# A change to a kernel

A Trainium2 kernel in raw Bass. Each change is traced through the code before it is run; then its result is given, and at the end why.

## The inputs

From the reference program:

~~~python
D_MODEL = 1024
BATCH = 1
SEQ = 256
DEPTH = 2
GRID_W = 64
HEAD_DIM = 64
EPS = 1e-6
ROPE_THETA = 10000.0
Q_BLOCK = 128
NEG_INF = -1e30
NA_HEADS = 4
NA_WIN_ROWS = 8
NA_WIN_COLS = 16
GQA_Q_HEADS = 6
GQA_KV_HEADS = 2
DIL_GROUPS = ((128, 1), (512, 4), (2048, 16))
DIL_HEADS_PER_GROUP = 2
DIL_HEADS = len(DIL_GROUPS) * DIL_HEADS_PER_GROUP
QA_W = NA_HEADS * HEAD_DIM
QB_W = GQA_Q_HEADS * HEAD_DIM
QC_W = DIL_HEADS * HEAD_DIM
KA_W = NA_HEADS * HEAD_DIM
KB_W = GQA_KV_HEADS * HEAD_DIM
KC_W = DIL_HEADS * HEAD_DIM
Q_W = QA_W + QB_W + QC_W
KV_W = KA_W + KB_W + KC_W
N_BRANCHES = 3
GATE_W = N_BRANCHES * D_MODEL
IN_W = Q_W + 2 * KV_W + GATE_W
BR_A = NA_HEADS * HEAD_DIM
BR_B = GQA_Q_HEADS * HEAD_DIM
BR_C = DIL_HEADS_PER_GROUP * HEAD_DIM
BRANCH_W = BR_A + BR_B + BR_C
FFN_DIM = 2816
N_EXPERTS = 8
TOP_K = 2
EXPERT_DIM = 3584
kernel_name = 'hybrid_gated_mixer_encoder'
_drawn_inputs = setup_inputs
def setup_inputs(seed: int = 0) -> dict:
    key = jax.random.key(seed)
    ks = jax.random.split(key, 12)
    n_dense = (DEPTH + 1) // 2
    n_moe = DEPTH // 2
    f32 = jnp.float32
    nrm = jax.random.normal
    x = nrm(ks[0], (BATCH, SEQ, D_MODEL), f32)
    norm_gains = 1.0 + 0.1 * nrm(ks[1], (DEPTH, 2, D_MODEL), f32)
    w_in = nrm(ks[2], (DEPTH, D_MODEL, IN_W), f32) * D_MODEL ** -0.5
    qk_gains = 1.0 + 0.1 * nrm(ks[3], (DEPTH, 3, 2, HEAD_DIM), f32)
    na_rpb = 0.1 * nrm(ks[4], (DEPTH, NA_HEADS, 2 * NA_WIN_ROWS - 1, 2 * NA_WIN_COLS - 1), f32)
    branch_scale = jnp.concatenate([
        jnp.full((BR_A,), BR_A ** -0.5, f32),
        jnp.full((BR_B,), BR_B ** -0.5, f32),
        jnp.full((BR_C,), BR_C ** -0.5, f32)])
    w_branch = nrm(ks[5], (DEPTH, BRANCH_W, D_MODEL), f32) * branch_scale[None, :, None]
    w_out = nrm(ks[6], (DEPTH, D_MODEL, D_MODEL), f32) * D_MODEL ** -0.5
    ffn_w_gu = nrm(ks[7], (n_dense, D_MODEL, 2 * FFN_DIM), f32) * D_MODEL ** -0.5
    ffn_w_down = nrm(ks[8], (n_dense, FFN_DIM, D_MODEL), f32) * FFN_DIM ** -0.5
    moe_router = nrm(ks[9], (n_moe, D_MODEL, N_EXPERTS), f32) * D_MODEL ** -0.5
    moe_w_gu = nrm(ks[10], (n_moe, N_EXPERTS, D_MODEL, 2 * EXPERT_DIM), f32) * D_MODEL ** -0.5
    moe_w_down = nrm(ks[11], (n_moe, N_EXPERTS, EXPERT_DIM, D_MODEL), f32) * EXPERT_DIM ** -0.5
    return {'x': x, 'norm_gains': norm_gains, 'w_in': w_in, 'qk_gains': qk_gains,
            'na_rpb': na_rpb, 'w_branch': w_branch, 'w_out': w_out,
            'ffn_w_gu': ffn_w_gu, 'ffn_w_down': ffn_w_down, 'moe_router': moe_router,
            'moe_w_gu': moe_w_gu, 'moe_w_down': moe_w_down}
def setup_inputs(seed=0):
    import zlib
    import numpy as np
    out = dict(_drawn_inputs(seed))
    spreads = {}
    factors = {}
    for name, (base, spread) in spreads.items():
        noise = np.random.default_rng([zlib.crc32(name.encode()), seed]).standard_normal(out[name].shape)
        drawn = base * np.exp(spread * noise) if base else spread * noise
        out[name] = __import__('jax').numpy.asarray(drawn.astype(out[name].dtype))
    for name, factor in factors.items():
        out[name] = (out[name] * factor).astype(out[name].dtype)
    return out
~~~

## The kernel

This version passes the check below. Parts that the changes do not touch are left out, as marked.

~~~python
from contextlib import ExitStack
import numpy as np
import concourse.bass as bass
from concourse import mybir
F32 = mybir.dt.float32
F32R = mybir.dt.float32r
I32 = mybir.dt.int32
ALU = mybir.AluOpType
ACT = mybir.ActivationFunctionType
AX_X = mybir.AxisListType.X
P = 128
SEQ, D_MODEL, DEPTH = 256, 1024, 2
BLOCKS = SEQ // P
DC = D_MODEL // P
HEAD = 64
GRID_W = 64
GRID_ROWS = SEQ // GRID_W
EPS = 1e-6
SCALE = HEAD ** -0.5
# ... lines 20 to 36 left out
FFN = 2816
EXPERTS, EXPERT_DIM = 8, 3584
SLOTS = 128
ROUNDS = -(-SEQ // SLOTS)
TILE = 2048
COLS = 512
# ... lines 43 to 46 left out
FFN_COLS = 256
# ... lines 48 to 59 left out
C_IOTA8 = C_IOTA + SLOTS
C_BAND = C_IOTA8 + EXPERTS
C_MOD4 = C_BAND + BLOCKS * SEQ
C_MOD16 = C_MOD4 + 4
C_COLM = C_MOD16 + 16
C_ROPE = C_COLM + GRID_W
C_ZERO = C_ROPE + 2 * 2 * BLOCKS * HEAD
C_END = C_ZERO + D_MODEL
NO_ROW = EXPERTS * SLOTS
def softmax_units():
    v0 = 0
    units = []
    for c in range(DIL_PER_GROUP):
        tiles = [((NA_HEADS + GQA_Q) // 2 + g, Q_HEADS // 2 + (NA_HEADS + GQA_KV) // 2 + g, c)
# ... lines 74 to 101 left out
    for layer in range(DEPTH):
# ... lines 103 to 124 left out
MOE = moe_tiles()
ND = len(DENSE)
PLACE = {t: n for n, t in enumerate(DENSE)}
WIDTH = [OC * 256 if kind == "branch" else TILE for kind, _, _ in DENSE] + [TILE] * len(MOE)
MOE_PLACE = {t: j for j, t in enumerate(MOE)}
def build(nc, x_in, norm_gains, w_in, qk_gains, na_rpb, w_branch, w_out, ffn_w_gu, ffn_w_down,
# ... lines 131 to 141 left out
    with ExitStack() as ctx:
        def sb(name, cols, dt=F32, scope=ctx):
            return scope.enter_context(nc.sbuf_tensor(name, [P, cols], dt))
        def sb_split(name, cols):
            with ExitStack() as scope:
                raw = sb(name, cols, F32, scope)
            return raw, sb(name + "_lo", cols, F32R)
        def sem(name):
            return ctx.enter_context(nc.semaphore(name))
# ... lines 151 to 158 stand in the diff
        qk_gain = sb("qk_gain", 6 * HEAD)
        gain_rows = sb("gain_rows", P)
        gainT = sb("gainT", 2 * DEPTH * DC)
        router_sb = sb("router_sb", DC * EXPERTS)
        router_hi, router_lo = sb("router_hi", DC * EXPERTS, F32R), sb("router_lo", DC * EXPERTS, F32R)
        neg_half = sb("neg_half", BLOCKS * QK_HEADS)
        sumsq = sb("sumsq", 2 * BLOCKS)
        rstd = sb("rstd", BLOCKS)
        head_ss = sb("head_ss", BLOCKS * QK_HEADS)
        head_rstd = sb("head_rstd", BLOCKS * QK_HEADS)
        neg_max = sb("neg_max", NU * BLOCKS)
        exp_sum = sb("exp_sum", NU * BLOCKS)
        exp_rsum = sb("exp_rsum", NU * BLOCKS)
        route = sb("route", 11 * BLOCKS * EXPERTS)
        pick = sb("pick", 9 * BLOCKS)
# ... lines 174 to 180 stand in the diff
            qkT_area = sb("qkT_area", QK_HEADS // 2 * SEQ, F32, early)
            bias_sb = sb("bias_sb", BLOCKS * NA_HEADS * SEQ, F32, early)
            probT_area = sb("probT_area", 6 * SEQ, F32, early)
            rope_tab = sb("rope_tab", 4 * 2 * BLOCKS * HEAD, F32, early)
            gate_area = sb("gate_area", 3 * DC * SEQ, F32, early)
            score_area = sb("score_area", BLOCKS * 3 * SEQ, F32, early)
# ... lines 187 to 193 stand in the diff
        hi_slot = [w_hi[:, s * TILE:(s + 1) * TILE] for s in range(HI_RING)]
        v_sb = v_area[:, :].rearrange("p (b n) -> p b n", b=BLOCKS)
# ... lines 196 to 201 left out
        hT = [pair(a_hi, a_lo, DC * SEQ, SEQ), pair(b_hi, b_lo, DC * SEQ, SEQ)]
        oT = pair(b_hi, b_lo, OC * SEQ, SEQ)
# ... lines 204 to 210 stand in the diff
        square = [score_area[:, i * COLS:(i + 1) * COLS] for i in range(2)]
        gate_y = [a[:, 0:2 * SEQ].rearrange("p (b t) -> p b t", b=2) for a in (score_area, prob_area)]
# ... lines 213 to 245 left out
        slot_weight = cut(1)
        logitsT = weigh.rearrange("p b t -> p (b t)")[0:EXPERTS, :]
        def route_tile(i):
            return route[:, i * BLOCKS * EXPERTS:(i + 1) * BLOCKS * EXPERTS].rearrange("p (b e) -> p b e", b=BLOCKS)
        lg, eq, cand, is_first, lg2, is_second, sel, gate, rank, gate_t, rank_t = [route_tile(i) for i in range(11)]
        rank_x, gate_x = [v.rearrange("p b e -> p (b e)").rearrange("p (e b) -> p e b", b=BLOCKS) for v in (rank_t, gate_t)]
        two = 2 * BLOCKS
# ... lines 253 to 258 stand in the diff
        router_loaded, router_hi_ready, router_ready = sem("router_loaded"), sem("router_hi_ready"), sem("router_ready")
        logitsT_done, logitsT_ready = sem("logitsT_done"), sem("logitsT_ready")
# ... lines 261 to 286 left out
        choose_ready, weigh_ready, picked_done, picked_ready = (
# ... lines 288 to 293 stand in the diff
        placeT_done, placeT_ready = sem("placeT_done"), sem("placeT_ready")
        silu_done, act_ready, actT_done, actT_ready = sem("silu_done"), sem("act_ready"), sem("actT_done"), sem("actT_ready")
        y_hi_ready, y_ready, scattered = sem("y_hi_ready"), sem("y_ready"), sem("scattered")
        dve_step = sem("dve_step")
# ... lines 298 to 307 left out
            return bank[g] if s == 0 else bank[4 + 2 * (s % 2) + g]
# ... lines 309 to 314 stand in the diff
            act.wait_ge(*landed)
            if free is not None:
                act.wait_ge(w_used, free)
            nc.scalar.copy(hi_slot[n % HI_RING][:, 0:WIDTH[n]], raw[:, 0:WIDTH[n]]).then_inc(hi_ready, 1)
        def split_lo(eng, n, slot, hi_count, begun=False):
            eng.wait_ge(hi_ready, hi_count)
            cols = slice(WIDTH[n] // 2 if begun else 0, WIDTH[n])
            raw, hi, lo = [v[:, cols] for v in (raw_slot[slot], hi_slot[n % HI_RING], lo_slot[slot])]
            eng.tensor_tensor(lo, raw, hi, ALU.subtract).then_inc(lo_ready, 1)
# ... lines 324 to 356 left out
        def passes(eng, first_picks, body, next_round=None):
            def one_round(first_item):
                first = isinstance(first_item, int)
# ... lines 360 to 373 left out
        def _(sp):
            def source(kind, layer, n):
                def rows(w):
                    return w.rearrange("(c p) n -> p c n", p=P)
                if kind == "qkv":
                    col = n // 2 * COLS
# ... lines 380 to 388 left out
                col = n * FFN_COLS + (FFN if kind == "u" else 0)
                return rows(ffn_w_gu[layer])[:, :, col:col + FFN_COLS]
            for b in range(BLOCKS):
                sp.dma_start(x[:, b, :], x_in[b * P:(b + 1) * P, :]).then_inc(x_loaded[b], 16)
            sp.dma_start(cst[:, C_IDENT:C_TRI], constants[:, C_IDENT:C_TRI]).then_inc(ident_loaded, 16)
            sp.dma_start(gain_rows[0:2 * DEPTH * DC, :], norm_gains.rearrange("l k (c p) -> (l k c) p", p=P))\
                .then_inc(gains_loaded, 16)
            for n, tile in enumerate(DENSE):
                if n == 2:
# ... lines 398 to 400 left out
                    sp.dma_start(attn_cst[:, :], constants[:, C_BAND:C_ZERO]).then_inc(cst_loaded, 16)
                    sp.dma_start(cst[:, C_TRI:], constants[:, C_TRI:C_BAND]).then_inc(cst_loaded, 16)
                    sp.dma_start(router, moe_router[0].rearrange("(c p) e -> p c e", p=P)).then_inc(router_loaded, 16)
                src = source(*tile)
                dst = raw_slot[n % DENSE_RING][:, 0:int(np.prod(src.shape[1:]))]
                if n >= DENSE_RING:
                    sp.wait_ge(w_used, n - DENSE_RING + 1)
                sp.dma_start(dst.rearrange("p (c n) -> p c n", c=src.shape[1]), src)\
                    .then_inc(slot_landed[n % DENSE_RING], 16)
            def load_tile(j, e):
                kind, f, half = MOE[j]
# ... lines 412 to 414 left out
                else:
                    col = f * COLS + (EXPERT_DIM if kind == "u" else 0)
                    w = moe_w_gu[0, e].rearrange("(c p) n -> p c n", p=P)
                    src = w[:, 4 * half:4 * half + 4, col:col + COLS]
                slot = moe_slot(j)
                sp.dma_start(raw_slot[slot].rearrange("p (c n) -> p c n", c=src.shape[1]), src)\
                    .then_inc(slot_landed[slot], 16)
            def load_first(before, e):
                for j in range(MOE_RING):
# ... lines 424 to 433 stand in the diff
                    load_tile(j, e)
                    if pick_next and j == MOE_TILES // 2:
                        load_picked(item, e)
            def load_round(first_item):
# ... lines 438 to 443 stand in the diff
                if slot < DENSE_RING:
                    sp.wait_ge(w_used, ND - DENSE_RING + dense_order.index(slot) + 1)
                elif slot < DENSE_RING + attn_slots:
                    sp.wait_ge(oT_ready, DEPTH * NU)
                else:
                    sp.wait_ge(merged_ready, DEPTH * DC)
                load_tile(j, 0)
            load_round(0)
            if OVER:
                sp.wait_ge(most_ready, 1)
# ... lines 454 to 458 left out
            sp.wait_ge(x_final, 1)
            sp.dma_start(out.rearrange("(b p) n -> p b n", p=P), x).then_inc(stored, 16)
            sp.wait_ge(stored, 16)
        @block.gpsimd
        def _(pool):
            steps = [0]
            def own(ins):
                steps[0] += 1
                ins.then_inc(pool_step, 1)
                pool.wait_ge(pool_step, steps[0])
# ... lines 469 to 482 left out
            def norm_power(k):
                for b in range(BLOCKS):
                    first, second = [sumsq[:, 2 * b + half:2 * b + half + 1] for half in range(2)]
                    pool.wait_ge(sumsq_done, 2 * BLOCKS * k + 2 * b + 2)
                    own(nc.gpsimd.tensor_scalar(first, first, second, EPS, ALU.add, ALU.add))
                    nc.gpsimd.tensor_tensor(rstd[:, b:b + 1], first, neg_half[:, 0:1], ALU.pow).then_inc(rstd_ready, 1)
            def head_power(layer, n):
# ... lines 490 to 493 left out
                half = neg_half[:, 0:BLOCKS * (hi - lo)].rearrange("p (b h) -> p b h", b=BLOCKS)
                nc.gpsimd.tensor_tensor(hr[:, :, lo:hi], v, half, ALU.pow).then_inc(head_rstd_ready, 1)
# ... lines 496 to 518 left out
            def bias_mask(layer):
                pool.wait_ge(bias_loaded, 16 * BLOCKS * 2 * NA_HEADS * (layer + 1))
                v = bias_sb[:, :].rearrange("p (n c) -> p n c", c=GRID_W)
                nc.gpsimd.tensor_tensor(v, v, colmask.unsqueeze(1).broadcast_to([P, v.shape[1], GRID_W]),
                                        ALU.add).then_inc(bias_ready, 1)
            for layer in range(DEPTH):
                first = PLACE[("qkv", layer, 0)]
# ... lines 526 to 542 left out
            for b in range(BLOCKS):
                nc.gpsimd.tensor_tensor(h[:, b, :], h[:, b, :], gain_row, ALU.mult).then_inc(h_scaled, 1)
# ... lines 545 to 548 left out
            own(nc.gpsimd.tensor_tensor(row_at, row_at, ranks, ALU.add))
            own(nc.gpsimd.tensor_scalar(rank, ranks, float(SLOTS), 2.0 * NO_ROW, ALU.is_ge, ALU.mult))
            own(nc.gpsimd.tensor_tensor(row_at, row_at, rank, ALU.add))
            for k, onehot in enumerate((is_first, is_second)):
                own(nc.gpsimd.tensor_tensor(row_of[:, k], row_at, onehot, ALU.mult))
            for n in (EXPERTS // 2, EXPERTS // 4, 1):
                v = row_of.rearrange("p k b e -> p (k b) e")
# ... lines 556 to 561 stand in the diff
                for b in range(BLOCKS):
# ... lines 563 to 568 stand in the diff
            split = Splitter(act, "hi")
            def norm_squares(k):
                for b in range(BLOCKS):
                    if k == 0:
                        act.wait_ge(x_loaded[b], 16)
                    for half in range(2):
                        if k:
                            act.wait_ge(x_ready, 4 * (k - 1) + 2 * b + half + 1)
                            act.wait_ge(rstd_ready, BLOCKS * k)
                        cols = slice(half * 512, (half + 1) * 512)
                        nc.scalar.activation(h[:, b, cols], x[:, b, cols], ACT.Square, scale=D_MODEL ** -0.5,
                                             accum_out=sumsq[:, 2 * b + half:2 * b + half + 1]).then_inc(sumsq_done, 1)
            def hT_hi(k):
                for c in range(DC):
# ... lines 583 to 588 left out
                    nc.scalar.activation(hT[k % 2][0][:, c, :], bank[4 + c % 4][:, c // 4 * SEQ:(c // 4 + 1) * SEQ],
                                         ACT.Copy, scale=gains[:, k, c:c + 1]).then_inc(hT_hi_ready, 1)
            def qkv_out(layer):
                for i in range(QKV_TILES):
# ... lines 593 to 606 left out
                    if 0 < width < COLS:
                        nc.scalar.copy(qk_sb[:, b, n * COLS:QK_W], bank[i % 4][:, 0:width])
                        nc.scalar.copy(v_sb[:, b, 0:COLS - width], bank[i % 4][:, width:]).then_inc(qkv_copied, 1)
                    elif width:
                        nc.scalar.copy(qk_sb[:, b, n * COLS:(n + 1) * COLS], bank[i % 4][:, :]).then_inc(qkv_copied, 1)
# ... lines 612 to 620 left out
            def exponents(layer, u):
# ... lines 622 to 624 left out
                for b in range(BLOCKS):
                    if kind == "B":
                        s = next(i for i, t in enumerate(SCORE_TILES) if t == (u, 0))
                        src, scale = bank[s % 3][:, b * SEQ:(b + 1) * SEQ], SCALE
                    else:
                        src, scale = score_area[:, b * n:(b + 1) * n], 1.0
# ... lines 631 to 642 left out
            def oT_hi_part(layer, u):
                rows, chunk = o_place(u)
                act.wait_ge(pv_done, NU * layer + u + 1)
                nc.scalar.copy(oT[0][rows, chunk, :], bank[3][rows, 0:SEQ]).then_inc(oT_hi_ready, 1)
# ... lines 647 to 649 left out
            def merged_hi_part(layer, m):
                act.wait_ge(merged_sum, DC * layer + m + 1)
                nc.scalar.copy(mergedT[0][:, m, :], gate_sum[m % 2]).then_inc(merged_hi_ready, 1)
            for layer in range(DEPTH):
# ... lines 654 to 701 left out
                if layer % 2 == 0:
                    for s in range(FFN_STEPS):
                        gate_tile = used(layer // 2, "g", s)
                        split.dense(gate_tile + 2)
                        if layer == 0 and 2 <= s < 6:
                            n = EXPERTS // 4
                            act.dma_start(
# ... lines 709 to 714 stand in the diff
                        nc.scalar.activation(ffn_act[s % 2], ffn_bank(s, 0)[:, :], ACT.Silu)\
                            .then_inc(ffn_silu_done, 1)
# ... lines 717 to 720 left out
            def picked_hi_part(item):
                for g in range(2):
                    act.wait_ge(picked_done, item * 2 + (g + 1))
                    nc.scalar.copy(pickedT[0][:, 4 * g:4 * g + 4, :].rearrange("p c t -> p (c t)"),
                                   bank[4 + g][:, :]).then_inc(picked_hi, 1)
# ... lines 726 to 728 left out
            def expert(item, e, more, first):
                def act_hi_part(f):
# ... lines 731 to 733 left out
                    nc.scalar.copy(actT[0][:, f % 2].rearrange("p j t -> p (j t)"), bank[6][:, :]).then_inc(act_hi, 1)
# ... lines 735 to 744 left out
                act_hi_part(FBLOCKS - 1)
                split.moe(item, MOE_TILES)
# ... lines 747 to 756 stand in the diff
            passes(act, first_picks, expert)
        @block.vector
        def _(dve):
            steps = [0]
            def own(ins):
                steps[0] += 1
                ins.then_inc(dve_step, 1)
                dve.wait_ge(dve_step, steps[0])
# ... lines 765 to 782 left out
            def head_sums(layer, i):
# ... lines 784 to 786 left out
                nc.vector.tensor_reduce(ss[:, b, 8 * n:8 * n + heads],
                                        square[i % 2][:, 0:heads * HEAD].rearrange("p (h d) -> p h d", d=HEAD),
                                        AX_X, ALU.add).then_inc(ss_done, 1)
# ... lines 790 to 827 left out
            def masked_scores(layer, u):
                tiles, _, _, kind = UNITS[u]
                n = len(tiles) * SEQ
                if kind != "B":
# ... lines 832 to 853 left out
                    dve.wait_ge(score_masked, len(MASKED_TILES) * layer + MASKED_TILES.index(s) + 1)
                    nc.vector.tensor_reduce(nmax[:, u, :], score_area[:, 0:BLOCKS * n].rearrange("p (b k) -> p b k", b=BLOCKS),
                                            AX_X, ALU.max, negate=True).then_inc(max_ready, 1)
                else:
# ... lines 858 to 861 left out
                    nc.vector.tensor_scalar(nmax[:, u, :], nmax[:, u, :], SCALE, None, ALU.mult).then_inc(max_ready, 1)
# ... lines 863 to 870 left out
            def oT_lo_part(layer, u):
                rows, chunk = o_place(u)
                dve.wait_ge(oT_hi_ready, NU * layer + u + 1)
                nc.vector.tensor_tensor(oT[1][rows, chunk, :], bank[3][rows, 0:SEQ], oT[0][rows, chunk, :],
                                        ALU.subtract).then_inc(oT_ready, 1)
            def merge(layer, m):
# ... lines 877 to 887 left out
                nc.vector.tensor_tensor(gate_yc[s], c[:, 0:SEQ], gatesT[:, 2 * DC + m, :], ALU.mult).then_inc(y_read, 1)
                dve.wait_ge(y_read, k + 1)
                own(nc.vector.tensor_tensor(gate_yab[s], gate_y[s][:, 0, :], gate_y[s][:, 1, :], ALU.add))
                nc.vector.tensor_tensor(gate_sum[s], gate_yab[s], gate_yc[s], ALU.add).then_inc(merged_sum, 1)
# ... lines 892 to 895 left out
            def split_router():
# ... lines 897 to 899 left out
                nc.vector.tensor_tensor(router_lo[:, :], router_sb[:, :], router_hi[:, :], ALU.subtract).then_inc(router_ready, 1)
            def add_residual(k, last_tile):
                for i in range(4):
# ... lines 903 to 907 left out
                    nc.vector.tensor_tensor(v, v, bank[i][:, :], ALU.add).then_inc(x_ready, 1)
            split = Splitter(dve, "lo")
            for layer in range(DEPTH):
                first = PLACE[("qkv", layer, 0)]
# ... lines 912 to 951 left out
                if layer % 2 == 0:
                    for s in range(FFN_STEPS):
# ... lines 954 to 964 left out
                        nc.vector.tensor_tensor(lo, ffn_act[s % 2], hi, ALU.subtract).then_inc(ffn_act_ready, 1)
# ... lines 966 to 968 left out
            v0, i0, v1, i1, gap, ex, den, w0, w1 = [pick_tile(i) for i in range(9)]
# ... lines 970 to 980 left out
            nc.vector.tensor_copy(logitsT, bank[0][0:EXPERTS, 0:SEQ]).then_inc(logitsT_ready, 1)
# ... lines 982 to 986 left out
            nc.vector.tensor_tensor(gap, v1, v0, ALU.subtract).then_inc(gap_ready, 1)
            nc.vector.tensor_tensor(sel, is_first, is_second, ALU.add).then_inc(sel_ready, 1)
# ... lines 989 to 995 left out
            nc.vector.tensor_copy(gate_x, gate.rearrange("p b e -> p e b")).then_inc(banks_read, 4)
# ... lines 997 to 999 left out
            nc.vector.tensor_scalar(rank_x, rank.rearrange("p b e -> p e b"), -1000.0, None, ALU.add).then_inc(ranks_ready, 1)
            dve.wait_ge(ranks_ready, 1)
            nc.vector.tensor_reduce(most[:, 0:1], bank[1][:, BLOCKS * EXPERTS:(BLOCKS + 1) * EXPERTS],
                                    AX_X, ALU.max).then_inc(most_ready, 1)
            def over_slots(v):
                return v.unsqueeze(2).broadcast_to([P, BLOCKS, SLOTS])
            def choose_tokens(item, e):
# ... lines 1007 to 1013 stand in the diff
                dve.wait_ge(picked_hi, item * 2 + (g + 1))
                nc.vector.tensor_tensor(lo, bank[4 + g][:, :], hi, ALU.subtract).then_inc(picked_ready, 1)
            def first_picks(item):
                choose_tokens(item, 0)
                split.moe(item, 1)
# ... lines 1019 to 1025 stand in the diff
                    up_tile = MOE_PLACE[("u", f, 1)]
                    split.moe(item, up_tile + 1 + 2)
                    dve.wait_ge(silu_done, item * FBLOCKS + f + 1)
                    dve.wait_ge(w_used, moe_used(item, up_tile))
                    nc.vector.tensor_tensor(moe_act[f % 2], moe_act[f % 2], bank[3][:, :], ALU.mult).then_inc(act_ready, 1)
                def act_split(f):
                    if f < FBLOCKS - 1:
                        split.moe(item, MOE_PLACE[("g", f + 1, 1)] + 1 + 2)
                    hi, lo = [v[:, f % 2].rearrange("p j t -> p (j t)") for v in actT]
                    dve.wait_ge(act_hi, item * FBLOCKS + f + 1)
# ... lines 1036 to 1074 stand in the diff
            passes(dve, first_picks, expert, next_round)
            dve.drain().then_inc(x_final, 1)
        @block.tensor
        def _(pe):
# ... lines 1079 to 1093 left out
            def norm_transposes(k):
                if k == 0:
                    pe.wait_ge(ident_loaded, 16)
                    pe.wait_ge(gains_loaded, 16)
                    rows = 2 * DEPTH * DC
                    nc.tensor.transpose(bank[0][:, 0:rows], gain_rows[0:rows, :], ident[0:rows, 0:rows]).then_inc(gainT_done, 1)
# ... lines 1100 to 1111 left out
            def scores(layer, u):
                for g, (qc, kc, half) in enumerate(UNITS[u][0]):
                    s = SCORE_TILES.index((u, g))
                    if s >= 3:
# ... lines 1116 to 1118 left out
                        else:
                            pe.wait_ge(score_masked, len(MASKED_TILES) * layer + MASKED_TILES.index(s - 3) + 1)
                    rows = slice(half * HEAD, (half + 1) * HEAD)
# ... lines 1122 to 1125 left out
            def prob_transposes(layer, u):
# ... lines 1127 to 1129 left out
                for g in range(len(tiles)):
# ... lines 1131 to 1133 left out
                    for kc in range(2):
                        for b in range(BLOCKS):
                            col = b * n + g * SEQ + kc * P
# ... lines 1137 to 1139 left out
            def values(layer, u):
                vcols = UNITS[u][1]
                pe.wait_ge(probT_ready, NS * layer + SCORE_TILES.index((u, len(vcols) - 1)) + 1)
                if NU * layer + u:
                    pe.wait_ge(oT_ready, NU * layer + u)
                rows, _ = o_place(u)
# ... lines 1146 to 1148 left out
            def attention(layer):
                x_hi, x_lo = hT[0]
                for n in range(QKV_TILES // 2):
                    for half in range(2):
                        w = dense_tile("qkv", layer, 2 * n + half, 4)
                        for b in range(BLOCKS):
# ... lines 1155 to 1157 left out
                            for c in range(4):
                                rows = 4 * half + c
                                tok = slice(b * P, (b + 1) * P)
                                if n == 0 and b == 0:
                                    pe.wait_ge(hT_ready, DC * 2 * layer + rows + 1)
# ... lines 1163 to 1183 left out
                for g in range(QKT_PAIRS):
# ... lines 1185 to 1190 left out
                    if g >= 4:
                        pe.wait_ge(qkT_ready[1], len(QKT_ACT) * layer + QKT_ACT.index(g - 4) + 1)
# ... lines 1193 to 1238 left out
            def rows_product(actT, w, chunks, first, last):
                for i in range(4):
                    tok, col = slice(i // 2 * P, (i // 2 + 1) * P), slice(i % 2 * 512, (i % 2 + 1) * 512)
# ... lines 1242 to 1284 left out
            for b in range(BLOCKS):
                last = nc.tensor.transpose(bank[0][:, SEQ + b * EXPERTS:SEQ + (b + 1) * EXPERTS],
                                           logitsT[:, b * P:(b + 1) * P], ident[0:EXPERTS, 0:EXPERTS])
# ... lines 1288 to 1290 left out
            nc.tensor.matmul(bank[1][:, 0:EXPERTS], tri, sel[:, 0, :], start=True, stop=True)
            nc.tensor.matmul(bank[1][:, EXPERTS:2 * EXPERTS], ones, sel[:, 0, :], start=True, stop=False)
            nc.tensor.matmul(bank[1][:, EXPERTS:2 * EXPERTS], tri, sel[:, 1, :], start=False, stop=True)
# ... lines 1294 to 1300 stand in the diff
                                                h[:, b, c * P:(c + 1) * P], choose[:, b, :],
                                                start=(b == 0), stop=(b == BLOCKS - 1))
                    if c % 4 == 3:
                        last.then_inc(picked_done, 1)
            def picked_transposes(item):
                pe.wait_ge(picked_loaded, item * 16)
                for c in range(DC):
                    last = nc.tensor.transpose(bank[4 + c // 4][:, (c % 4) * SLOTS:(c % 4 + 1) * SLOTS],
                                               picked[:, c * P:(c + 1) * P], ident)
                    if c % 4 == 3:
                        last.then_inc(picked_done, 1)
            def first_picks(item):
# ... lines 1313 to 1325 stand in the diff
                            else:
                                pe.wait_ge(act_ready, item * FBLOCKS + f)
                        for c in range(4):
                            rows = 4 * half + c
                            last = product(bank[2 + "gu".index(kind)][:, :], (pickedT[0][:, rows, :], pickedT[1][:, rows, :]),
                                           (w[0][:, c, :], w[1][:, c, :]), rows == 0, rows == DC - 1)
                        last.then_inc(w_used, 1)
                def act_transposes(f):
# ... lines 1334 to 1341 stand in the diff
                def down(f, half):
                    w = moe_tile(item, "d", f, half, 2)
                    if half == 0:
# ... lines 1345 to 1352 left out
                for f in range(FBLOCKS):
                    up("g", f)
                    if f:
# ... lines 1356 to 1363 stand in the diff
                        last.then_inc(placeT_done, 1)
# ... lines 1365 to 1369 left out
                down(FBLOCKS - 1, 0)
# ... lines 1371 to 1379 stand in the diff
                    last.then_inc(scattered, 1)
            passes(pe, first_picks, expert)
def constant_table():
    t = np.zeros((P, C_END), np.float32)
# ... lines 1384 to 1403 left out
    for b in range(BLOCKS):
        pos = b * P + p
        row, col, line = angles(pos // GRID_W, HEAD // 2), angles(pos % GRID_W, HEAD // 2), angles(pos, HEAD)
# ... lines 1407 to 1428 left out
        args.append(nc.dram_tensor(name, a.shape, mybir.dt.from_np(a.dtype), kind="ExternalInput").ap())
# ... lines 1430 to 1433 left out
~~~

## The check

Each version is built for the chip and then run in the instruction-level simulator with its race detector on. The run must end, and the outputs must be finite and agree with the reference within bounds. A version can fail by a data race, a semaphore race, a deadlock, NaN or inf, wrong values, a read of memory that it has not written, or a refusal by the build. The simulator fills memory that was never written with NaN and refuses most reads of bytes that still belong to an earlier tile.

## Change 1, to the kernel above

~~~diff
--- before.py
+++ after.py
@@ -151,8 +151,8 @@
         bank = [ctx.enter_context(nc.psum_tensor(f"bank{i}", [P, 512], F32)) for i in range(8)]
         w_hi = sb("w_hi", HI_RING * TILE, F32R)
         slots = [sb_split(f"w_slot{i}", TILE) for i in range(DENSE_RING)]
-        (a_raw, a_hi), a_lo = sb_split("a", DC * SEQ), sb("a_lo_part", DC * SEQ, F32R)
-        b_hi, b_lo = sb("b_hi", DC * SEQ, F32R), sb("b_lo", DC * SEQ, F32R)
+        (a_raw, a_hi), (a2_raw, a_lo) = sb_split("a", DC * SEQ), sb_split("a2", DC * SEQ)
+        (b_raw, b_hi), (b2_raw, b_lo) = sb_split("b", DC * SEQ), sb_split("b2", DC * SEQ)
         x_sb = sb("x_sb", BLOCKS * D_MODEL)
         h_sb = sb("h_sb", BLOCKS * D_MODEL)
         cst = sb("cst", C_BAND)
@@ -174,7 +174,9 @@
         most = sb("most", 1, I32)
         rows_f = sb("rows_f", 3 * BLOCKS * EXPERTS + 2 * BLOCKS)
         rows_i = sb("rows_i", 2 * BLOCKS, I32)
+        came_i = sb("came_i", 2 * BLOCKS, I32)
         picked_rows = nc.dram_tensor("picked_rows", (NO_ROW + 1, D_MODEL), F32).ap()
+        y_rows = nc.dram_tensor("y_rows", (NO_ROW + 1, D_MODEL), F32).ap()
         with ExitStack() as early:
             attn_cst = sb("attn_cst", C_ZERO - C_BAND, F32, early)
             v_area = sb("v_area", BLOCKS * KV_W, F32, early)
@@ -187,7 +189,7 @@
             prob_area = sb("prob_area", BLOCKS * 3 * SEQ, F32, early)
         slots += [sb_split(f"w_slot{i}", TILE) for i in range(DENSE_RING, MOE_RING)]
         moe_area = sb("moe_area", 2 * COLS + 2 * BLOCKS * SLOTS + 1)
-        y_hi, y_lo = sb("y_hi", D_MODEL, F32R), sb("y_lo", D_MODEL, F32R)
+        (y_raw, y_hi), y_lo = sb_split("y", D_MODEL), sb("y_lo_part", D_MODEL, F32R)
         placeT = sb("placeT", SEQ, F32R)
         raw_slot = [raw[:, :] for raw, _ in slots]
         lo_slot = [lo[:, :] for _, lo in slots]
@@ -204,7 +206,8 @@
         mergedT = pair(a_hi, a_lo, DC * SEQ, SEQ)
         ffn_actT = [v.rearrange("p (s j) t -> p s j t", s=2) for v in pair(a_hi, a_lo, 4 * SEQ, SEQ)]
         pickedT = pair(a_hi, a_lo, DC * SLOTS, SLOTS)
-        picked = a_raw[:, DC * SLOTS:DC * SLOTS + D_MODEL]
+        picked, *more_rows = [v[:, DC * SLOTS:DC * SLOTS + D_MODEL] for v in (a_raw, a2_raw, b_raw, b2_raw)]
+        came = [picked, *more_rows]
         actT = [v.rearrange("p (f j) t -> p f j t", f=2) for v in pair(b_hi, b_lo, 2 * JB * SLOTS, SLOTS)]
         qkT = qkT_area[:, :].rearrange("p (c t) -> p c t", t=SEQ)
         bias = bias_sb[:, :].rearrange("p (b h k) -> p b h k", b=BLOCKS, h=NA_HEADS)
@@ -253,6 +256,7 @@
         row_of = rows_f[:, 0:two * EXPERTS].rearrange("p (k b e) -> p k b e", k=2, b=BLOCKS)
         row_at = rows_f[:, two * EXPERTS:(two + BLOCKS) * EXPERTS].rearrange("p (b e) -> p b e", b=BLOCKS)
         row_f = rows_f[:, (two + BLOCKS) * EXPERTS:]
+        rank_f = rows_f[:, 0:two]
         def pick_tile(i):
             return pick[:, i * BLOCKS:(i + 1) * BLOCKS]
         x_loaded, ident_loaded, gains_loaded, cst_loaded = [sem(f"x_block{b}_loaded") for b in range(BLOCKS)], sem("ident_loaded"), sem("gains_loaded"), sem("cst_loaded")
@@ -288,6 +292,7 @@
             sem("weigh_ready"), sem("choose_ready"), sem("picked_done"), sem("picked_ready"))
         picked_hi, act_hi = sem("picked_hi"), sem("act_hi")
         gain_row_loaded, h_scaled = sem("gain_row_loaded"), sem("h_scaled")
+        no_row_zeroed, y_copied, y_stored, came_ready = sem("no_row_zeroed"), sem("y_copied"), sem("y_stored"), sem("came_ready")
         rows_zeroed, ranks_ready, dispatched, picked_loaded = (
             sem("rows_zeroed"), sem("ranks_ready"), sem("dispatched"), sem("picked_loaded"))
         banks_read = sem("banks_read")
@@ -309,6 +314,10 @@
         def o_place(u):
             col = UNITS[u][2]
             return slice(col % P, col % P + HEAD), col // P
+        def by_expert(rows):
+            return rows[0:NO_ROW, :].rearrange("(e t) n -> e t n", t=SLOTS)
+        def on_chip(item):
+            return item - (EXPERTS - 2)
         def moe_slot(j):
             return slot_order[j % MOE_RING]
         def split_hi(act, n, landed, raw, free):
@@ -424,10 +433,9 @@
                     sp.wait_ge(w_used, moe_used(before, MOE_TILES - MOE_RING + j))
                     load_tile(j, e)
             def load_picked(item, e):
-                by_expert = picked_rows[0:NO_ROW, :].rearrange("(e t) n -> e t n", t=SLOTS)
                 sp.wait_ge(dispatched, 16 * 2 * BLOCKS)
                 sp.wait_ge(picked_done, item * 2 + 2)
-                sp.dma_start(picked, by_expert[e + 1]).then_inc(picked_loaded, 16)
+                sp.dma_start(picked, by_expert(picked_rows)[e + 1]).then_inc(picked_loaded, 16)
             def load_rest(item, e, pick_next=False):
                 for j in range(MOE_RING, MOE_TILES):
                     sp.wait_ge(w_used, moe_used(item, j - MOE_RING))
@@ -438,6 +446,9 @@
                 with sp.Fori(0, EXPERTS - 1) as e:
                     load_rest(first_item + e, e, isinstance(first_item, int))
                     load_first(first_item + e, e + 1)
+                    if isinstance(first_item, int):
+                        sp.wait_ge(y_copied, (first_item + e) * 2 + 2)
+                        sp.dma_start(by_expert(y_rows)[e], y_raw[:, :]).then_inc(y_stored, 16)
                 load_rest(first_item + (EXPERTS - 1), EXPERTS - 1)
             for j in range(MOE_RING):
                 slot = slot_order[j]
@@ -556,6 +567,9 @@
                 total = row_f.unsqueeze(2) if n == 1 else v[:, :, 0:n]
                 own(nc.gpsimd.tensor_tensor(total, v[:, :, 0:n], v[:, :, n:2 * n], ALU.add))
             own(nc.gpsimd.tensor_scalar(rows_i[:, :], row_f, float(NO_ROW), None, ALU.min))
+            own(nc.gpsimd.tensor_scalar(rank_f, row_f, float(NO_ROW - SLOTS), float(NO_ROW), ALU.is_ge, ALU.mult))
+            own(nc.gpsimd.tensor_tensor(rank_f, rank_f, row_f, ALU.max))
+            own(nc.gpsimd.tensor_scalar(came_i[:, :], rank_f, float(NO_ROW), None, ALU.min))
             pool.wait_ge(rows_zeroed, 16 * 4)
             pool.wait_ge(h_scaled, BLOCKS)
             for k in range(2):
@@ -563,6 +577,12 @@
                     i = k * BLOCKS + b
                     nc.gpsimd.indirect_dma_start(picked_rows, bass.IndirectOffsetOnAxis(ap=rows_i[:, i:i + 1], axis=0),
                                                  h[:, b, :], None).then_inc(dispatched, 16)
+            pool.wait_ge(no_row_zeroed, 16)
+            pool.wait_ge(picked_done, 2 * EXPERTS)
+            pool.wait_ge(y_stored, 16 * (EXPERTS - 1))
+            for i in range(2 * BLOCKS):
+                nc.gpsimd.indirect_dma_start(came[i], None, y_rows,
+                                             bass.IndirectOffsetOnAxis(ap=came_i[:, i:i + 1], axis=0)).then_inc(came_ready, 16)
         @block.scalar
         def _(act):
             gains_by_layer = qk_gains.rearrange("l a b d -> l (a b d)")
@@ -709,6 +729,8 @@
                                 picked_rows[(s - 2) * n * P:(s - 1) * n * P, :].rearrange("(e p) n -> p e n", p=P),
                                 constants[:, C_ZERO:C_END].unsqueeze(1).broadcast_to([P, n, D_MODEL]))\
                                 .then_inc(rows_zeroed, 16)
+                        if layer == 0 and s == 6:
+                            act.dma_start(y_rows[NO_ROW:NO_ROW + 1, :], constants[0:1, C_ZERO:C_END]).then_inc(no_row_zeroed, 16)
                         act.wait_ge(w_used, gate_tile)
                         if s >= 2:
                             act.wait_ge(ffn_act_ready, s - 1)
@@ -747,10 +769,17 @@
                 if more:
                     split.moe(item + 1, 2)
                 act.wait_ge(w_used, moe_used(item, MOE_TILES - 1))
-                act.wait_ge(placeT_ready, item + 1)
-                for g in range(2):
-                    nc.scalar.activation(y_hi[:, g * 512:(g + 1) * 512], bank[g][:, :], ACT.Copy,
-                                         scale=slot_weight).then_inc(y_hi_ready, 1)
+                if first and more:
+                    act.wait_ge(picked_hi, item * 2 + 2)
+                    for g in range(2):
+                        nc.scalar.copy(y_raw[:, g * 512:(g + 1) * 512], bank[g][:, :]).then_inc(y_copied, 1)
+                else:
+                    act.wait_ge(placeT_ready, on_chip(item))
+                    if first:
+                        act.wait_ge(y_stored, 16 * (EXPERTS - 1))
+                    for g in range(2):
+                        nc.scalar.activation(y_hi[:, g * 512:(g + 1) * 512], bank[g][:, :], ACT.Copy,
+                                             scale=slot_weight).then_inc(y_hi_ready, 1)
                 if more:
                     split.moe(item + 1, 3)
                     picked_hi_part(item + 1)
@@ -1007,7 +1036,7 @@
                 nc.vector.tensor_tensor(choose, iota.unsqueeze(1).broadcast_to([P, BLOCKS, SLOTS]),
                                         over_slots(rank_x[:, e, :]), ALU.is_equal).then_inc(choose_ready, 1)
             def weigh_tokens(item, e):
-                dve.wait_ge(choose_ready, item + 1)
+                dve.wait_ge(choose_ready, on_chip(item) + 1)
                 nc.vector.tensor_tensor(weigh, choose, over_slots(gate_x[:, e, :]), ALU.mult).then_inc(weigh_ready, 1)
             def picked_lo_part(item, g):
                 hi, lo = [v[:, 4 * g:4 * g + 4, :].rearrange("p c t -> p (c t)") for v in pickedT]
@@ -1019,7 +1048,8 @@
                 picked_lo_part(item, 0)
                 split.moe(item, 2)
                 picked_lo_part(item, 1)
-                weigh_tokens(item, 0)
+                if not isinstance(item, int):
+                    weigh_tokens(item, 0)
                 split.moe(item, 3)
             def expert(item, e, more, first):
                 def act_product(f):
@@ -1036,39 +1066,55 @@
                     nc.vector.tensor_tensor(lo, bank[6][:, :], hi, ALU.subtract).then_inc(actT_ready, 1)
                 def add_rows(first, end):
                     for i in range(first, end):
-                        dve.wait_ge(scattered, item * 4 + (i + 1))
+                        dve.wait_ge(scattered, (on_chip(item) - 1) * 4 + (i + 1))
                         v = x[:, i // 2, (i % 2) * 512:(i % 2 + 1) * 512]
                         nc.vector.tensor_tensor(v, v, bank[SCATTER_BANKS[i]][:, :], ALU.add).then_inc(banks_read, 1)
+                def add_came(i):
+                    k, b = divmod(i, BLOCKS)
+                    dve.wait_ge(came_ready, 16 * 2 * BLOCKS)
+                    nc.vector.scalar_tensor_tensor(out=x[:, b, :], in0=came[i], scalar=(w0, w1)[k][:, b:b + 1], in1=x[:, b, :],
+                                                   op0=ALU.mult, op1=ALU.add).then_inc(dve_step, 1)
+                    steps[0] += 1
+                    dve.wait_ge(dve_step, steps[0])
+                scatters = not (first and more)
+                if first and not more:
+                    choose_tokens(item, e)
+                    weigh_tokens(item, e)
                 for f in range(FBLOCKS):
                     if f:
                         act_split(f - 1)
                     act_product(f)
-                    if f == 0:
-                        dve.wait_ge(placeT_done, item + 1)
+                    if f == 0 and scatters:
+                        dve.wait_ge(placeT_done, on_chip(item))
                         nc.vector.tensor_copy(placeT[:, :], bank[7][:, 0:SEQ])
                         nc.vector.tensor_reduce(slot_weight, bank[7][:, SEQ:], AX_X, ALU.add).then_inc(placeT_ready, 1)
-                    if f == 1 and more:
+                    if f == 1 and more and not first:
                         choose_tokens(item + 1, e + 1)
-                    if f == 3 and more:
+                    if f == 3 and more and not first:
                         weigh_tokens(item + 1, e + 1)
+                    if f >= 3 and first and not more:
+                        add_came(f - 3)
                 split.moe(item, MOE_PLACE[("d", FBLOCKS - 2, 0)] + 1 + 2)
                 act_split(FBLOCKS - 1)
                 split.moe(item, MOE_TILES)
                 if more:
                     split.moe(item + 1, 2)
-                dve.wait_ge(placeT_ready, item + 1)
-                for g in range(2):
-                    col = slice(g * 512, (g + 1) * 512)
-                    dve.wait_ge(y_hi_ready, item * 2 + (g + 1))
-                    nc.vector.scalar_tensor_tensor(out=y_lo[:, col], in0=bank[g][:, :], scalar=slot_weight,
-                                                   in1=y_hi[:, col], op0=ALU.mult, op1=ALU.subtract).then_inc(y_ready, 1)
+                if scatters:
+                    dve.wait_ge(placeT_ready, on_chip(item))
+                    for g in range(2):
+                        col = slice(g * 512, (g + 1) * 512)
+                        dve.wait_ge(y_hi_ready, (on_chip(item) - 1) * 2 + (g + 1))
+                        nc.vector.scalar_tensor_tensor(out=y_lo[:, col], in0=bank[g][:, :], scalar=slot_weight,
+                                                       in1=y_hi[:, col], op0=ALU.mult, op1=ALU.subtract).then_inc(y_ready, 1)
                 for g in range(2):
                     if more:
                         picked_lo_part(item + 1, g)
-                    add_rows(g, g + 1)
+                    if scatters:
+                        add_rows(g, g + 1)
                 if more:
                     split.moe(item + 1, 3)
-                add_rows(2, 4)
+                if scatters:
+                    add_rows(2, 4)
             def next_round(r):
                 nc.vector.tensor_scalar(rank_t, rank_t, -float(SLOTS), None, ALU.add).then_inc(expert_rank, 1)
                 dve.wait_ge(expert_rank, r)
@@ -1294,7 +1340,7 @@
             nc.tensor.matmul(bank[1][:, 2 * EXPERTS:3 * EXPERTS], ones, sel[:, 0, :], start=True, stop=False)
             nc.tensor.matmul(bank[1][:, 2 * EXPERTS:3 * EXPERTS], ones, sel[:, 1, :], start=False, stop=True).then_inc(rank_done, 1)
             def gather(item):
-                pe.wait_ge(choose_ready, item + 1)
+                pe.wait_ge(choose_ready, 1 if isinstance(item, int) else on_chip(item) + 1)
                 for c in range(DC):
                     for b in range(BLOCKS):
                         last = nc.tensor.matmul(bank[4 + c // 4][:, (c % 4) * SLOTS:(c % 4 + 1) * SLOTS],
@@ -1313,13 +1359,14 @@
                 pe.wait_ge(h_scaled, BLOCKS)
                 gather(item)
             def expert(item, e, more, first):
+                scatters = not (first and more)
                 def up(kind, f):
                     for half in range(2):
                         w = moe_tile(item, kind, f, half, 4)
                         if f == 0 and kind == "g":
                             pe.wait_ge(picked_ready, item * 2 + half + 1)
-                        if f == 0 and half == 0:
-                            pe.wait_ge(banks_read, item * 4 + 1 + "gu".index(kind))
+                        if f == 0 and half == 0 and not first:
+                            pe.wait_ge(banks_read, (on_chip(item) - 1) * 4 + 1 + "gu".index(kind))
                         if f and half == 0:
                             if kind == "g":
                                 pe.wait_ge(silu_done, item * FBLOCKS + f)
@@ -1334,8 +1381,8 @@
                     pe.wait_ge(act_ready, item * FBLOCKS + f + 1)
                     if f:
                         pe.wait_ge(actT_ready, item * FBLOCKS + f)
-                    else:
-                        pe.wait_ge(banks_read, item * 4 + 3)
+                    elif not first:
+                        pe.wait_ge(banks_read, (on_chip(item) - 1) * 4 + 3)
                     for j in range(JB):
                         last = nc.tensor.transpose(bank[6][:, j * P:(j + 1) * P], moe_act[f % 2][:, j * P:(j + 1) * P], ident)
                     last.then_inc(actT_done, 1)
@@ -1356,8 +1403,11 @@
                         act_transposes(f - 1)
                     up("u", f)
                     if f == 0:
-                        pe.wait_ge(banks_read, item * 4 + 4)
-                        pe.wait_ge(weigh_ready, item + 1)
+                        if not scatters:
+                            continue
+                        if not first:
+                            pe.wait_ge(banks_read, (on_chip(item) - 1) * 4 + 4)
+                        pe.wait_ge(weigh_ready, on_chip(item))
                         for i, table in enumerate((choose, weigh)):
                             for b in range(BLOCKS):
                                 last = nc.tensor.transpose(bank[7][:, i * SEQ + b * P:i * SEQ + (b + 1) * P], table[:, b, :], ident)
@@ -1371,9 +1421,9 @@
                 down(FBLOCKS - 1, 1)
                 if more:
                     picked_transposes(item + 1) if first else gather(item + 1)
-                for i in range(4):
+                for i in range(4 if scatters else 0):
                     if i < 2:
-                        pe.wait_ge(y_ready, item * 2 + i + 1)
+                        pe.wait_ge(y_ready, (on_chip(item) - 1) * 2 + i + 1)
                     for y in (y_hi, y_lo):
                         last = nc.tensor.matmul(bank[SCATTER_BANKS[i]][:, :], placeT[:, (i // 2) * P:(i // 2 + 1) * P],
                                                 y[:, (i % 2) * 512:(i % 2 + 1) * 512], start=y is y_hi, stop=y is y_lo)
~~~

### Trace

1. The diff, in order.
 - Allocation: `a2`, `b`, `b2` and `y` become raw/F32R pairs over the same bytes. `came_i`, DRAM `y_rows`, four `came` views and `rank_f` are new.
 - Semaphores: `no_row_zeroed`, `y_copied`, `y_stored` and `came_ready` are new, with helpers `by_expert` and `on_chip(item) = item - 6`.
 - SP: `load_picked` uses the helper, and round one stores `y_raw` to `y_rows[e]`.
 - Pool: computes `came_i`, then does four indirect gathers.
 - ACT: zeroes row 1024. For experts 0 to 6 it copies banks 0/1 to `y_raw`; otherwise it writes `y_hi`.
 - DVE: choose/weigh are moved, `add_came` is new, and place/scatter work happens only when `scatters`.
 - PE: `banks_read` waits are dropped in round one; placeT transposes and scatter are skipped for experts 0 to 6.

2. Do the raw pairs overlap live data? `picked` and the other views take columns 1024:2048. `pickedT` takes 0:1024 of a/a2. `actT` takes 2*JB*SLOTS columns, and with JB = 4 (a 512-column block over 128) that is 0:1024 of b/b2. The gathers also wait for `picked_done` >= 16, which follows the item-7 transposes of `picked`, so the views are free by then. The names `b_lo`, `a_lo`, `y_lo_part` and `y_lo` do not collide with each other. Closed.

3. Are the gathered rows right? A row in 896..1023 or above passes `is_ge` 896 and becomes 1024 after multiply, max and min. Rows 0..895 remain. Experts 0..6 store exactly 7*128 = 896 rows, and row 1024 is zeroed. Pool waits `no_row_zeroed` 16 and `y_stored` 112, which is the total of seven DMAs, so partial counts cannot satisfy it. `rank_f` overwrites only `row_of`, whose sum already lies in `row_f`. Each step uses `own`. Every gathered byte has a writer.

4. Are the new counts consistent? Item 7 gives `on_chip` = 1. `choose_ready`: item 0 gives 1, item 7 gives 2, and `weigh_tokens(7)` waits for 2. The first `weigh_ready` is 1 and PE waits for 1. `placeT_done` and `placeT_ready` wait for 1. `y_hi_ready`, `y_ready` and `scattered` start from base 0. Item 8 has `on_chip` 2: choose 3, weigh 2, scatter base 4. `gather(8)` waits for `choose_ready` 3. `banks_read` is 4 initially and 8 after item 7; item 8 waits for 5 to 8. These agree.

5. Does dropping `banks_read` in round one expose banks 2, 3 or 6? The last silu and product reads of an expert precede `act_ready`, which `act_transposes` waits for. Bank 6 reads precede `actT_ready`, and the printed counts carry that chain. With no scatter from experts 0 to 6 there is no scatter reader to protect. At item 0, `picked_ready` comes from DVE after its router reads. Closed.

6. Banks 0/1: ACT copies them to `y_raw`, and PE for item e+1 no longer waits for `y_ready`. PE must wait for `picked_ready` of item e+1. That follows DVE's `picked_lo_part`, which follows `picked_hi` of e+1. ACT issues `picked_hi_part(item + 1)` after the two copies, and the Trainium skill (PSUM page) states that ScalarE's queue is strict FIFO. The next down product is ordered after the copies.

7. `add_came` at item 7 runs for f = 3,4,5,6, giving i = 0..3 if FBLOCKS = 3584/512 = 7. i//2 selects w0 or w1 and i%2 the token block, matching the order of `came_i`. It waits for `came_ready` 64 and then `dve_step`. Before the gathers Pool waits for `no_row_zeroed`, for `picked_done` 16 and for the stores of experts 0 to 6, none of which needs item 7's `add_came`, so there is no cycle. The operands are fp32 in SBUF and the scalar is `[P, 1]`. Closed.

8. The `continue` at f = 0 skips whatever stands after the placeT block in the loop. Lines 1365 to 1369 are left out; the f = 0 trip cannot use a previous block's `down`, and no claim is made about them.

9. Who protects `y_raw` between experts? Writer: `nc.scalar.copy(y_raw[...], bank[g]).then_inc(y_copied, 1)`. Reader: `sp.dma_start(by_expert(y_rows)[e], y_raw[:, :]).then_inc(y_stored, 16)`.
 - e = 0: ACT copies, `y_copied` reaches 2, SP waits for 2 and starts the store.
 - e = 1: before overwriting `y_raw`, ACT waits for `w_used` of the last tile and `picked_hi` >= 1*2+2 = 4. It does not wait for `y_stored` >= 16.
 - `picked_hi` is raised by ACT itself: `picked_hi_part(1)` ran at the end of expert 0, so the value is already 4 and the wait holds nothing back.
 - e = 6: `picked_hi` >= 14, again ACT's own earlier work, while store 5 may be outstanding.

10. Can another chain order the store's read before the next copy? `y_stored` is new, so all its waits are in the diff: Pool for 112, and ACT for 112 at item 7 under `if first`. Both come after all seven stores. SP waits for `y_copied` before a store but never for `y_stored`. After store 0, SP issues the remaining weight loads of expert 1, and ACT waits for their landing. The Trainium skill (DMA page) says a later descriptor's completion on one queue of one engine implies an earlier one finished reading, yet nothing orders DMAs across the 16 engines, and names the completion semaphore as the ordering a kernel author has. The store and loads share SP's rings with k = 16, so silicon may well be safe in practice, but no semaphore carries the store's completion to the copy.

11. Is the last overwrite closed? At item 7 the `y_hi` write over the same bytes waits for `y_stored` 112. That one is closed; the six overwrites by experts 1 to 6 have only the self-satisfied wait.

12. Weighing: indices, counts, bank reuse and the gather hold where printed. The one fault is a write to `y_raw` in expert 1 against the unfinished DMA read of expert 0. It is present in the dependency structure on every schedule, even when expert 1's long compute makes bad bytes unlikely. The race detector should meet it at the second expert's copy. The remaining chance of a pass is that queue order through later SP loads counts as ordering.

Verdict before the run: it fails with a data race (chance of passing: 13 in 100).

### Result

The version was refused by the build.

~~~text
AssertionError: tensor_tensor on nc.gpsimd: max with in0 dt.float32, in1 dt.float32 and out dt.float32 has no Pool-engine datapath: with a floating-point out the Pool engine runs only pow, or add, subtract and mult on floating-point inputs (neuron-cc: NCC_IBIR766 "the Pool engine only supports pow/add/subtract/mult for float TensorTensor", or NCC_IXCG966 / NCC_IXCG083 when in0 is a 32- or 64-bit integer); use nc.vector.tensor_tensor
  line 1481, in kernel: build(nc, *args, out)
  line 473, in build: @block.gpsimd
  line 571, in _: own(nc.gpsimd.tensor_tensor(rank_f, rank_f, row_f, ALU.max))
~~~

## Trying a fix

The message refuses `own(nc.gpsimd.tensor_tensor(rank_f, rank_f, row_f, ALU.max))`, a line that the change adds. Both inputs and the output are views of `rows_f`, which is float32, and the Pool engine has no float tensor-tensor maximum; it has pow, add, subtract and mult. No step of the trace tests the operation against the engine. The repair must still turn rows of 896 or more into 1024 and keep rows 0 to 895. The preceding line gives 1024 or 0. Adding `row_f` gives at least 1920 or the row itself, and the following `min` with 1024 then yields the same `came_i` as the maximum. Changing the opcode keeps the work on Pool without another engine handoff. The neighbouring `tensor_scalar` forms already occur in the passing kernel, and no other printed Pool tensor-tensor uses max.

~~~diff
--- before.py
+++ after.py
@@ -569,5 +569,5 @@
             own(nc.gpsimd.tensor_scalar(rows_i[:, :], row_f, float(NO_ROW), None, ALU.min))
             own(nc.gpsimd.tensor_scalar(rank_f, row_f, float(NO_ROW - SLOTS), float(NO_ROW), ALU.is_ge, ALU.mult))
-            own(nc.gpsimd.tensor_tensor(rank_f, rank_f, row_f, ALU.max))
+            own(nc.gpsimd.tensor_tensor(rank_f, rank_f, row_f, ALU.add))
             own(nc.gpsimd.tensor_scalar(came_i[:, :], rank_f, float(NO_ROW), None, ALU.min))
             pool.wait_ge(rows_zeroed, 16 * 4)
~~~

Float add is supported on Pool, its small integers are exact, and the final clamp preserves every index, so the refusal should disappear. No count or space changes. The main hidden risk is the reuse of `y_raw`: no wait names the store, but ACT waits for weight loads issued after it, and on each shared ring their writes follow the store's read. That order probably closes the race, provided the spread matches. Left-out lines and the new indirect gathers carry the remaining risk. Chance of passing: 68 in 100.

The patched version passed the check.

The run confirms that the build takes the float add and that the simulator accepts the program and its values; it was not run on a chip. The patch cures the fault for the check and gives up no part of the change. The forecast's "no wait names the store" is too wide: Pool and, at item 7, ACT wait for `y_stored` 112. Only the overwrites by experts 1 to 6 lack such a wait. No other printed place needs this mend.

## Why change 1 failed

The deciding rule is the builder's: a Pool `tensor_tensor` with a floating-point output has only pow, or add, subtract and mult on floating-point inputs. It comes from the message. Before the change the printed Pool `tensor_tensor` lines kept to pow, add and mult, and the clamp to `NO_ROW` was a `tensor_scalar` with `min`.

On a chip. The build refuses this version, so no program exists and nothing reaches a chip.

The trace in hindsight. Step 3 walked past the fault. It reads "becomes 1024 after multiply, max and min" and checks the arithmetic and the writers, but does not ask whether the Pool engine may execute a float `max` of two tensors. That was a new operand form to check, though the pattern of the older lines alone does not prove the rule.

Steps 9 to 12 forecast a race on `y_raw` that the patched version keeps unchanged, and the race detector accepted it. Step 11's "only the self-satisfied wait" is false: ACT also waits for `w_used` of the overwriting expert's last tile. That tile's load was issued on SP after the preceding store, and its split waits for `landed`; the count passed there stands in left-out lines and is taken to be the full landing count. Store and load both have 128 partitions outermost, so k = 16 for each, as step 10 says. Within one ring a later packet's write comes after an earlier packet's read, and the full count covers all 16 rings. Step 10 came close to this and then set it aside because no semaphore names the store. Step 12's "The one fault is a write to `y_raw`" is therefore false as well: that write is ordered after the read, and the fault that stopped the build is the float `max`.

To carry over. When a change adds a Pool `tensor_tensor`, check its ALU operation together with the input and output dtypes: by the builder's message, a float output allows only pow, or add, subtract and mult on float inputs. Before calling a buffer reuse after a DMA read a race, follow the full landing counts of later loads on the same queue and the same engines.
